# Transformer layer: gated convolution, latent attention, and routed experts

A Trainium2 kernel in Tile, and a series of changes to it. Each change is traced through the code, then its result is given.

The kernel runs one layer over 1088 token rows as nine row tiles: normalisation, a gated short convolution, latent attention with eight heads, and a top-two mixture of 32 experts with an overflow loop for experts that receive more than `CAP` rows. Most matrix products use fp32 operands split into a high part, copied on ScalarE, and a low part, usually subtracted on VectorE; `mm3` accumulates three products in PSUM. The projection loop `for i in range(NT + 3)` is a software pipeline that stores keys, queries and values in the DRAM tiles `knd`, `qnd` and `vd`, from which attention loads them per head or head pair. Outside the overflow loop, expert weights arrive through `w_dma` into tagged slots and are split into `weh` and `wel` tiles. The tile framework orders reads and writes of each tile by code order and hands out a tag's slots in the order of first writes.

## The inputs

The reference program's inputs, by name, type and shape:

~~~text
x_prompt: float32 [1, 1024, 1024]
x_sample: float32 [1, 64, 1024]
cache_kv_latent: float32 [1, 1, 128, 256]
cache_k_rope: float32 [1, 1, 128, 32]
state_conv: float32 [1, 1, 2, 512]
p_prompt: float32 [1, 1, 1024, 256]
p_sample: float32 [1, 1, 64, 256]
g_mix: float32 [1, 1024]
w_in: float32 [1, 1024, 4128]
g_cq: float32 [1, 256]
w_uq: float32 [1, 256, 768]
g_qn: float32 [1, 64]
g_qr: float32 [1, 32]
g_ckv: float32 [1, 256]
w_ukv: float32 [1, 256, 1024]
g_kn: float32 [1, 64]
g_kr: float32 [1, 32]
w_oa: float32 [1, 512, 1024]
conv_w: float32 [1, 3, 512]
w_oc: float32 [1, 512, 1024]
w_o: float32 [1, 1024, 1024]
g_ffn: float32 [1, 1024]
w_rg: float32 [1, 1024, 4]
b_rg: float32 [1, 4]
w_re: float32 [1, 1024, 32]
b_re: float32 [1, 32]
w1: float32 [1, 32, 1024, 256]
w3: float32 [1, 32, 1024, 256]
w2: float32 [1, 32, 256, 1024]
g_ple: float32 [1, 1024]
w_pg: float32 [1, 1024, 1024]
w_ple: float32 [1, 256, 1024]
~~~

## The kernel

This version passes the check below. Parts that the changes do not touch are left out, as marked.

~~~python
from contextlib import ExitStack
import concourse.bass as bass
import concourse.tile as tile
from concourse import mybir
from concourse._compat import with_exitstack
F32 = mybir.dt.float32
F32R = mybir.dt.float32r
BF16 = mybir.dt.bfloat16
I32 = mybir.dt.int32
AF = mybir.ActivationFunctionType
OP = mybir.AluOpType
AX = mybir.AxisListType
PSUM = bass.MemoryType.PSUM
T = 1088
NP = 1024
NS = 64
NT = 9
D = 1024
KD = 8
NH = 8
NK = 1216
NKP = 1280
EPS = 1e-6
SCALE = 96 ** -0.5
TB = 384
CH = ((0, 384), (384, 384), (768, 320))
TN = [128] * 8 + [64]
NE = 32
CAP = 96
NOV = 22
NOROW = 2200.0
A2 = 2 * T
DEEP = 5
@with_exitstack
def body(ctx, tc, a):
    nc = tc.nc
    def pool(name, bufs=1, side=None, space=None):
        kw = dict(name=name, bufs=bufs, reuse_waits="tile")
        if side:
            kw["side"] = side
        if space:
            kw["space"] = space
        return tc.tile_pool(**kw)
    def opened(*args, **kw):
        st = ExitStack()
        return st, st.enter_context(pool(*args, **kw))
    def hi(dst, src):
        nc.scalar.copy(dst, src)
    def lo(dst, src, h, eng=None):
        (eng or nc.vector).tensor_tensor(out=dst, in0=src, in1=h.bitcast(F32), op=OP.subtract)
    def mm3(ps, sh, sl, mh, ml, first, last):
        r = nc.tensor.matmul(ps, sh, mh, start=first, stop=False)
        nc.tensor.matmul(ps, sh, ml, start=False, stop=False)
        nc.tensor.matmul(ps, sl, mh, start=False, stop=last)
        return r
# ... lines 56 to 58 left out
    def load(p, shape, src, tag, bufs):
        raw = p.tile(shape, F32, name=tag + "_r", tag=tag + "_r", bufs=bufs)
        nc.sync.dma_start(raw, src)
        return raw
    def split(p, raw, shape, tag, bufs, eng=None):
        h = p.tile(shape, F32R, name=tag + "h", tag=tag + "h", bufs=bufs)
        l = p.tile(shape, F32R, name=tag + "l", tag=tag + "l", bufs=bufs)
        hi(h, raw)
        lo(l, raw, h[:], eng)
        return h, l
    def rstd(out, ss, scale, n):
        nc.gpsimd.tensor_scalar(out=out, in0=ss, scalar1=scale, scalar2=EPS, op0=OP.mult, op1=OP.add)
        nc.gpsimd.tensor_tensor(out=out, in0=out, in1=mhalf[:out.shape[0], :n], op=OP.pow)
    def rstd_c(out, ss, cvec, n):
        nc.gpsimd.tensor_tensor(out=out, in0=ss, in1=cvec, op=OP.mult)
        nc.gpsimd.tensor_scalar(out=out, in0=out, scalar1=1.0, scalar2=EPS, op0=OP.mult, op1=OP.add)
        nc.gpsimd.tensor_tensor(out=out, in0=out, in1=mhalf[:out.shape[0], :n], op=OP.pow)
    keep = ctx.enter_context(pool("keep"))
    ident = keep.tile([128, 128], F32, name="ident")
    mhalf = keep.tile([128, 16], F32, name="mhalf")
    nc.gpsimd.memset(mhalf, -0.5)
    dram = ctx.enter_context(tc.tile_pool(name="dram", bufs=1, space=bass.MemoryType.DRAM))
    gscr = dram.tile([2, 8, 128, T], F32, name="gscr")
    qnd = [dram.tile([4, 128, n, 192], F32, name=f"qnd{n}{j}") for j, n in enumerate((4, 4, 1))]
    knd = [dram.tile([4, 128, n, 128], F32, name=f"knd{n}{j}") for j, n in enumerate((4, 4, 2))]
    ycd = dram.tile([8, 128, T - TB], F32, name="ycd")
    wsd = dram.tile([16, 2, 128, KD * 128], F32, name="wsd")
    vd = dram.tile([NH, 128, 10, 128], F32, name="vd")
    x1d = dram.tile([T, D], F32, name="x1d")
    h2d = dram.tile([T, D], F32, name="h2d")
    Yd = dram.tile([A2, D], F32, name="Yd")
    psA, pb = opened("pb", bufs=8, space=PSUM)
    def bank():
        return pb.tile([128, 512], F32, name="bk", tag="bk")
    hbs, hbp = opened("hTB")
    hB = [hbp.tile([128, KD, T - TB + 64 * (n == "h")], F32R, name=f"hTB{n}") for n in "hl"]
    hs, hp = opened("hTA")
    hA = [hp.tile([128, KD, TB], F32R, name=f"hTA{n}") for n in "hl"]
    def hT(o, n):
        x, b = (hA, 0) if o < TB else (hB, TB)
        return x[0][:, :, o - b:o - b + n], x[1][:, :, o - b:o - b + n]
    def zT(o, n):
        return zTh[:, :, o:o + n], zTl[:, :, o:o + n]
    zs, zp = opened("z", side="right")
    zTh = zp.tile([128, 4, T], F32R, name="zTh")
    zTl = zp.tile([128, 4, T], F32R, name="zTl")
    ws, wp = opened("win", bufs=2, side="right")
    wraw = {}
    wsp = {}
    def g_load(g):
        wraw[g] = load(wp, [128, KD, 128], a["wing"][g], "w", 2)
    def g_split(g):
        wsp[g] = split(wp, wraw.pop(g), [128, KD, 128], "w", 2)
    def g_mm(ps, o, n, w, src, k0, k1, nk):
        xh, xl = src(o, n)
        r = [mm3(ps[:, :n], w[0][:, k], w[1][:, k], xh[:, k], xl[:, k], k == 0, k == nk - 1) for k in range(k0, k1)]
        return r[0]
    UW = T + 4
    def spans(o, n):
        return [(s, e, d) for s, e, d in ((o, min(o + n, NP), 0), (max(o, NP), o + n, 2)) if e > s]
    cs_, cp = opened("conv")
    stc = cp.tile([128, 4, 2], F32, name="stc")
    cw = cp.tile([128, 4, 3], F32, name="cw")
    cst = cp.tile([128, 4, 4], F32, name="cst")
    ct_t = {}
    def ev_c(ct):
        csb = cp.tile([128, T], F32, name="csb", bufs=1)
        ct_t["c", ct] = csb
        def f(ps, o, n):
            nc.scalar.copy(csb[:, o:o + n], ps[:, :n])
        return f
    def ev_x(ct):
        csb = ct_t["c", ct]
        u = cp.tile([128, UW], F32, name="u", bufs=1)
# ... lines 133 to 135 left out
        def f(ps, o, n):
            for s, e, d in spans(o, n):
                nc.vector.tensor_tensor(out=u[:, s + d + 2:e + d + 2], in0=csb[:, s:e], in1=ps[:, s - o:e - o],
                                        op=OP.mult)
            if o + n == T:
                nc.vector.tensor_copy(cst[:, ct, 0:2], u[:, 1024:1026])
                nc.vector.tensor_copy(cst[:, ct, 2:4], u[:, 1090:1092])
                cv = cp.tile([128, UW - 2], F32, name="cv", bufs=1)
                ct_t["v", ct] = cv
                nc.scalar.activation(cv, u[:, 0:UW - 2], AF.Copy, scale=cw[:, ct, 0:1])
                for k in (1, 2):
                    nc.vector.scalar_tensor_tensor(out=cv, in0=u[:, k:k + UW - 2], scalar=cw[:, ct, k:k + 1], in1=cv,
                                                   op0=OP.mult, op1=OP.add)
        return f
    def ev_b(ct):
        cv = ct_t["v", ct]
        zf = cp.tile([128, T], F32, name="zf", bufs=1)
        def f(ps, o, n):
            for s, e, d in spans(o, n):
                nc.vector.tensor_tensor(out=zf[:, s:e], in0=cv[:, s + d:e + d], in1=ps[:, s - o:e - o], op=OP.mult)
            hi(zTh[:, ct, o:o + n], zf[:, o:o + n])
            lo(zTl[:, ct, o:o + n], zf[:, o:o + n], zTh[:, ct, o:o + n])
# ... lines 158 to 160 left out
    grow = xp.tile([1, D], F32, name="grow")
    nc.scalar.dma_start(grow, a["gbig"][0:1, :])
    one1 = xp.tile([1, 128], F32, name="one1")
    nc.vector.memset(one1, 1.0)
    xt_, hx_, rs_ = {}, {}, {}
    def A0(i):
        xt_[i] = xp.tile([128, D], F32, name="xt", bufs=3)[:TN[i]]
        nc.sync.dma_start(xt_[i], a["x"][128 * i:128 * i + TN[i]])
    def A1(i):
        junk = xp.tile([128, D], F32, name="junk")[:TN[i]]
        ss = xp.tile([128, 1], F32, name="ss", bufs=3)[:TN[i]]
        nc.scalar.activation(junk, xt_[i], AF.Square, accum_out=ss)
        rs_[i] = xp.tile([128, 1], F32, name="rs", bufs=3)[:TN[i]]
        rstd(rs_[i], ss, 1.0 / D, 1)
    hb_ = {}
    def B(i):
        hx = xp.tile([128, D], F32, name="hx", bufs=2)[:TN[i]]
# ... lines 178 to 251 left out
    def ev_a(d):
        gm = gs_["p"].tile([128, TB], F32, name="gma")
        def f(ps, o, n):
            nc.scalar.activation(gm[:, o:o + n], ps[:, :n], AF.Sigmoid)
            if o + n == TB:
                nc.gpsimd.dma_start(gscr[1, d, :, 0:TB], gm)
        return f
    def ev_g(d):
        gm = gs_["p"].tile([128, T], F32, name="gmc")
        gm_t[d] = gm
        def f(ps, o, n):
            nc.scalar.activation(gm[:, o:o + n], ps[:, :n], AF.Sigmoid)
# ... lines 264 to 266 left out
        def f(ps, o, n):
            if o < TB:
                nc.vector.tensor_tensor(out=gm[:, o:o + n], in0=gm[:, o:o + n], in1=ps[:, :n], op=OP.mult)
            else:
                nc.vector.tensor_scalar(out=gm[:, o:o + n], in0=ps[:, :n], scalar1=0.5, scalar2=None, op0=OP.mult)
                if o + n == T:
                    nc.gpsimd.dma_start(gscr[0, d, :, 0:TB], gm[:, 0:TB])
                    nc.gpsimd.dma_start(ycd[d], gm[:, TB:])
# ... lines 275 to 335 left out
    kpe = lp.tile([32, NK], F32, name="kpe")
    gcol = lp.tile([64, 2], F32, name="gcol")
    qgain = lp.tile([96, 1], F32, name="qgain")
    gsm = lp.tile([128, 576], F32, name="gsm")
    gcq, gckv = gsm[:, 0:256], gsm[:, 256:512]
    gqr, gkr = gsm[:, 512:544], gsm[:, 544:576]
    cnorm = lp.tile([128, 32], F32, name="cnorm")
    rope = lp.tile([128, NT, 32], F32, name="rope")
    rq = lp.tile([128, NT, 64], F32, name="rq")
    rk = lp.tile([128, NT, 64], F32, name="rk")
    pl = lp.tile([128, 2, 128], F32, name="pl")
# ... lines 347 to 379 left out
    def L_stat(i):
        p1, p2 = st3[i]
        ss = lp.tile([128, 3], F32, name="ss3", bufs=2)
        cq = lp.tile([128, 256], F32, name="cq", bufs=2)
        ltk = lp.tile([128, 288], F32, name="ltk", bufs=2)
# ... lines 385 to 390 left out
        rs = lp.tile([128, 3], F32, name="rs3", bufs=2)
        rstd_c(rs, ss, cnorm[:, 16:19], 3)
        st3[i] += [rs, cq, ltk]
    def L_norm(i):
        p1, p2, rs, cq, ltk = st3[i]
        c0, n = 128 * i, TN[i]
        nc.vector.scalar_tensor_tensor(out=cq, in0=p1[:, 0:256], scalar=rs[:, 0:1], in1=gcq, op0=OP.mult, op1=OP.mult)
        nc.vector.scalar_tensor_tensor(out=ltk[:, 0:256], in0=p2[:, 0:256], scalar=rs[:, 1:2], in1=gckv,
                                       op0=OP.mult, op1=OP.mult)
        tk = lp.tile([128, 2, 32], F32, name="tk", bufs=2)
        for w2 in range(2):
            nc.vector.scalar_tensor_tensor(out=tk[:, w2], in0=p2[:, 256:288], scalar=rs[:, 2:3],
                                           in1=rk[:, i, 32 * w2:32 * w2 + 32], op0=OP.mult, op1=OP.mult)
        nc.vector.tensor_tensor(out=ltk[:, 256:272], in0=tk[:, 0, 0:16], in1=tk[:, 1, 16:32], op=OP.subtract)
        nc.vector.tensor_tensor(out=ltk[:, 272:288], in0=tk[:, 1, 0:16], in1=tk[:, 0, 16:32], op=OP.add)
        nc.sync.dma_start(a["o_lat"][c0:c0 + n], ltk[:n])
        st3[i] = [cq, ltk]
    def L_tr(i):
        cq, ltk = st3[i]
        ps, ps2 = bank(), bank()
        for j in range(2):
            nc.tensor.transpose(ps[:, 128 * j:128 * j + 128], cq[:, 128 * j:128 * j + 128], ident)
            nc.tensor.transpose(ps[:, 256 + 128 * j:384 + 128 * j], ltk[:, 128 * j:128 * j + 128], ident)
        nc.tensor.transpose(ps2[0:32, 0:128], ltk[:, 256:288], ident)
        st3[i] = [ps, ps2]
    def L_ev(i):
        ps, ps2 = st3.pop(i)
        c0, n = 128 * i, TN[i]
        v = ps.rearrange("p (j n) -> p j n", j=4)[:, :, 0:n]
        ch, th, tl = (lp.tile([128, 2, 128], F32R, name=nm, bufs=2) for nm in ("cqTh", "latTh", "latTl"))
        cl = lp.tile([128, 2, 128], F32R, name="cqTl", bufs=2) if n == 128 else None
        hi(ch[:, :, 0:n], v[:, 0:2])
        lo(cl if n == 128 else ch[:, :, n:], v[:, 0:2], ch[:, :, 0:n])
        hi(th[:, :, 0:n], v[:, 2:4])
        lo(tl[:, :, 0:n], v[:, 2:4], th[:, :, 0:n])
        if n < 128:
            hi(th[:, :, n:], pl[:, :, 0:128 - n])
            lo(tl[:, :, n:], pl[:, :, 0:128 - n], th[:, :, n:])
        cqT[i], latT[i] = (ch, cl), (th, tl)
        nc.scalar.copy(kpe[:, c0:c0 + n], ps2[0:32, 0:n])
    def L_past():
        th = lp.tile([128, 2, 128], F32R, name="latTh", bufs=2)
        hi(th[:, :, 0:64], pl[:, :, 64:128])
        lo(th[:, :, 64:128], pl[:, :, 64:128], th[:, :, 0:64])
        latT[9] = (th, None)
    def q_a(i):
        xh, xl = cqT.pop(i)
        qn = hwp.tile([128, NH, 96], F32, name="qn")
        ss = hwp.tile([128, 16], F32, name="ssq")
# ... lines 440 to 452 left out
        rs = hwp.tile([128, 16], F32, name="rsq")
        rstd_c(rs, ss, cnorm[:, 0:16], 16)
        st4["q", i] = (ps2, rs, qn)
    def q_b(i):
        ps2, rs, qn = st4.pop(("q", i))
        pe = hwp.tile([128, NH, 32], F32, name="pe", bufs=1)
# ... lines 459 to 464 left out
        tt = hwp.tile([128, 2, NH, 32], F32, name="tt", bufs=1)
# ... lines 466 to 471 left out
    def kv_a(i):
        xh, xl = latT.pop(i)
        kn = hwp.tile([128, NH, 64], F32, name="kn")
        V = hwp.tile([128, NH, 128], F32R, name="V", bufs=1)
        p2 = [bank(), bank()]
        for b in range(2):
            for k in range(2):
                wh, wl = (x[:, 512 * b:512 * b + 512] for x in wk[k])
                if i < 9:
                    mm3(p2[b], xh[:, k], xl[:, k], wh, wl, k == 0, k == 1)
                else:
                    mm2(p2[b], xh[:, k], wh, wl, k == 0, k == 1)
            if i == 9:
                fold(p2[b], kn.rearrange("p h c -> p (h c)"))
        nc.scalar.activation(kn.rearrange("p h c -> p (h c)"), p2[0], AF.Square)
        ss = hwp.tile([128, 8], F32, name="ssk")
        nc.vector.tensor_reduce(out=ss, in_=kn, axis=AX.X, op=OP.add)
        rs = hwp.tile([128, 8], F32, name="rsk")
        rstd(rs, ss, 1.0 / 64, 8)
        for par in range(2):
            src = p2[1].rearrange("p (j t c) -> p j t c", t=2, c=64)[:, :, par]
            vi = V.rearrange("p (j t) c -> p j t c", t=2)[:, :, par]
            vh = vi[:, :, 64 * par:64 * par + 64]
            hi(vh, src)
            lo(vi[:, :, 64 - 64 * par:128 - 64 * par], src, vh)
        nc.sync.dma_start(vd[:, :, i].rearrange("h p c -> p h c"), V.bitcast(F32))
        st4["k", i] = (p2[0], rs, kn)
    def kv_b(i):
        p, rs, kn = st4.pop(("k", i))
        nc.vector.tensor_tensor(out=kn, in0=p.rearrange("p (h c) -> p h c", h=8),
                                in1=rs[:, :, None].to_broadcast([128, NH, 64]), op=OP.mult)
        nc.sync.dma_start(knd[i // 4][:, :, i % 4].rearrange("q p c -> p q c"), kn.rearrange("p (q t) c -> p q (t c)", t=2))
    FCH = [c for c in CH if c[0] >= TB]
    fw, fps, psF = {}, {}, []
    def fg_load(j):
        if j < 16:
            fw[j] = [fgp.tile([128, KD, 128], F32R, name=f"fw{s}") for s in range(2)]
            for s in range(2):
                nc.gpsimd.dma_start(fw[j][s].rearrange("p k n -> p (k n)"), wsd[j, s])
    def fg_mm(j, c, k0):
        o, n = FCH[c]
        if k0 == 0:
            fps[j] = psF[0].tile([128, 512], F32, name="fg") if psF else bank()
            if j % 2:
                fw["y", j] = fgp.tile([128, 384], F32, name="fy", bufs=1)
                nc.sync.dma_start(fw["y", j][:, :n], ycd[j // 2, :, o - TB:o - TB + n])
        first = g_mm(fps[j], o, n, fw[j], hT, k0, k0 + 2, KD)
        if pace:
            tc.add_manual_dep(first.ins, pace[-1].name,
                              mybir.DependencyInfo(mybir.DependencyClass.Sync, mybir.DependencyReason.DATA),
                              reason="paced filling")
    def fg_ev(j, c):
        o, n = FCH[c]
        gt = fgp.tile([128, 384], F32, name="fgm")
# ... lines 526 to 539 left out
    def fill_n(n):
        for _ in range(n):
            if fill:
                fill.pop(0)()
    us, up = opened("wup", side="right")
    for nm, n, dst in (("wuq", 768, wu), ("wukv", 1024, wk)):
        for k in range(2):
            r = up.tile([128, 1024], F32, name="wup_r", tag="wup_r", bufs=1)
            nc.sync.dma_start(r[:, 0:n], a[nm][:, k])
            dst.append(split(up, r[:, 0:n], [128, n], f"{nm}{k}", 1))
    hws, hwp = opened("hw", bufs=2, side="right")
    kq, vv = {}, {}
    def kq_load(p, ta=0, tb=3):
        if ta == 0:
            kq[p] = (qk.tile([128, NT, 192], F32, name="qs_", bufs=1), qk.tile([128, 10, 128], F32, name="ks_", bufs=1))
        qs_, ks_ = kq[p]
        for t in range(ta, tb):
            k1, q1 = min(10, 4 * t + 4), min(NT, 4 * t + 4)
            nc.sync.dma_start(ks_[:, 4 * t:k1], knd[t][p])
            nc.sync.dma_start(qs_[:, 4 * t:q1], qnd[t][p])
    def v_load(h):
        vv[h] = qk.tile([128, 10, 128], F32R, name="vs_", bufs=2)
        nc.gpsimd.dma_start(vv[h], vd[h])
    def prep_k(h, t0, get=None):
        par = h % 2
        kn = kq[h // 2][1]
        nt = min(4, 10 - t0)
        ps = get() if get else pT.tile([128, 512], F32, name="tp")
        for t in range(nt):
            nc.tensor.transpose(ps[0:64, 128 * t:128 * t + 128], kn[:, t0 + t, 64 * par:64 * par + 64], ident)
        c = 128 * t0
        n = min(128 * nt, NK - c)
        hi(kTh[par][0:64, c:c + n], ps[0:64, :n])
        lo(kTl[par][0:64, c:c + n], ps[0:64, :n], kTh[par][0:64, c:c + n])
    def prep_q(h, t0, get=None):
        par = h % 2
        qn = kq[h // 2][0]
        nt = min(4, NT - t0)
        ps = get() if get else pT.tile([128, 512], F32, name="tp")
        for t in range(nt):
            nc.tensor.transpose(ps[0:96, 128 * t:128 * t + 128], qn[:, t0 + t, 96 * par:96 * par + 96], ident)
        c = 128 * t0
        n = min(128 * nt, T - c)
        nc.scalar.activation(qTh[par][0:96, c:c + n], ps[0:96, 0:n], AF.Copy, scale=qg)
        nc.vector.scalar_tensor_tensor(out=qTl[par][0:96, c:c + n], in0=ps[0:96, 0:n], scalar=qg,
                                       in1=qTh[par][0:96, c:c + n].bitcast(F32), op0=OP.mult, op1=OP.subtract)
    def preps(h):
        return [lambda t0=t0, f=f: f(h, t0) for t0 in ((0, 4, 8) if h else (8,)) for f in (prep_k, prep_q)]
    for i in range(NT + 3):
# ... lines 589 to 591 left out
        if i == NT - 1:
            gs_["q"].close()
            hs.close()
            fgs, fgp = opened("fgate", bufs=2)
            fg_load(0)
            qks, qk = opened("qk")
            kT = qk.tile([112, 4, NK], F32R, name="kT")
            qT = qk.tile([112, 4, T], F32R, name="qT")
            kTh, kTl, qTh, qTl = ([x[:, s + j] for j in range(2)] for x in (kT, qT) for s in (0, 2))
            qg = qk.tile([96, 1], F32, name="qg")
            nc.vector.tensor_copy(qg, qgain)
            nc.gpsimd.dma_start(kT[96:112], a["kmask"])
            nc.gpsimd.dma_start(qT[96:112], a["qmask"])
        if i == 2:
            L_past()
            kv_a(9)
            kv_b(9)
# ... lines 609 to 613 left out
        if i == NT + 1:
            for j in range(2):
                nc.scalar.copy(kTh[j][64:96, :], kpe)
                lo(kTl[j][64:96, :], kpe, kTh[j][64:96, :])
        if i >= 3:
            q_a(i - 3)
            kv_a(i - 3)
            q_b(i - 3)
            kv_b(i - 3)
        if i == NT + 1:
            kq_load(0, 0, 2)
        if i >= NT:
            fill_n(4)
        if i == NT + 2:
            kq_load(0, 2, 3)
            for t0 in (0, 4):
                prep_k(0, t0, bank)
                prep_q(0, t0, bank)
# ... lines 632 to 635 left out
    lat.close()
    ats, aop = opened("ao", side="right")
    aT = [aop.tile([128, T], F32, name=f"aT{j}") for j in range(4)]
    pps, pp = opened("pp", bufs=2, side="right")
    psS = ExitStack()
    pS = psS.enter_context(pool("psS", bufs=2, space=PSUM))
    pT = psS.enter_context(pool("psT", bufs=2, space=PSUM))
    pO = psS.enter_context(pool("psO", bufs=1, space=PSUM))
    psF.append(psS.enter_context(pool("psF", bufs=1, space=PSUM)))
    UN = []
# ... lines 646 to 650 left out
    def geo(i):
        if i < 8:
            return 0, 128 * (i + 1), 128 * i, 0
        return NP, 192, 960, 64
    def u_S(u):
        h, i = UN[u]
# ... lines 657 to 660 left out
        ps = pS.tile([128, 2, 512], F32, name="S")
# ... lines 662 to 667 left out
    def u_max(u):
        s, nch, nk = un[u]
        nm = pp.tile([128, 1], F32, name="nm", bufs=6)
        nc.vector.tensor_reduce(out=nm, in_=s, axis=AX.XY, op=OP.max, negate=True)
        un[u].append(nm)
    def u_exp(u):
        s, nch, nk, nm = un[u]
        P = pp.tile([128, 1024], F32, name="P", bufs=4)
        sm = pp.tile([128, 1], F32, name="sm", bufs=6)
        nc.scalar.activation(P[:, :nk].rearrange("p (c w) -> p c w", c=nch), s, AF.Exp, bias=nm, accum_out=sm)
        un[u] = [P, nk, sm]
    def u_norm(u):
        P, nk, sm = un[u]
        ri = pp.tile([128, 1], F32, name="ri", bufs=6)
# ... lines 682 to 684 left out
    def u_T(u):
        h, i = UN[u]
        P, nk, _ = un.pop(u)
        if i == 8 or i % 2 == 0:
            z = "B" if i in (0, 8) or (i == 2 and h) else "A"
            px["cur"] = [pp.tile([128, 8 if z == "A" else 4, 256], F32R, name=nm_ + z, bufs=1) for nm_ in ("Ph", "Pl")]
        X = px["cur"]
# ... lines 692 to 695 left out
        for t0 in range(0, nt, 4):
            m = min(4, nt - t0)
            ps = pT.tile([128, 512], F32, name="tp")
# ... lines 699 to 712 left out
    def u_PV(u):
# ... lines 714 to 716 left out
        X = px.pop(u)
        po = pO.tile([128, 256], F32, name="po")
# ... lines 719 to 724 left out
        else:
# ... lines 726 to 730 left out
            c0, n = 128 * (i - 1), 256
        return h, po, c0, n
    def u_out(h, po, c0, n):
        j, par = divmod(h, 2)
        g = slice(64 * par, 64 * par + 64)
        o = slice(64 - 64 * par, 128 - 64 * par)
        tmp = pp.tile([128, 256], F32, name="otmp", bufs=1)
        nc.scalar.copy(tmp[g, :n], po[o, :n])
        nc.vector.tensor_tensor(out=aT[j][g, c0:c0 + n], in0=tmp[g, :n], in1=po[g, :n], op=OP.add)
    todo = []
    v_load(0)
    v_load(1)
    for f in preps(0):
        f()
    NU = len(UN)
    ET = mybir.EngineType
# ... lines 747 to 781 left out
    tab = ptab.tile([128, 64], F32, name="tab")
    fxs, fx = opened("flex")
    NHL, NY = 6, 3
    def slot(j, shape, dt, name):
        return (fx if j < 24 else fx2[0]).tile(shape, dt, name=name, tag=f"fx{j}", bufs=1)
    fx2 = []
    EP = ((0, 1), (2, 3), (8, 9), (6, 7), (4, 5))
    MCH = ((0, 384), (384, 384), (768, 320))
    mT = [[slot(3 * (2 * (i // 3) + s) + i % 3, [128, KD, 128], F32R, f"mT{i}{s}") for s in range(2 - (i == 8))]
          for i in range(NT)]
    eraw, wsl = {}, {}
    wdma = []
    def w_dma(dst, src, eng=nc.sync):
        r = eng.dma_start(dst, src)
        if len(wdma) >= DEEP:
            tc.add_manual_dep(r.ins, wdma[-DEEP].name,
                              mybir.DependencyInfo(mybir.DependencyClass.Sync, mybir.DependencyReason.DATA),
                              reason="bounded queue")
        wdma.append(r.ins)
    def e_load(e, js=range(6)):
        for j in js:
            r = slot(3 * EP[e % len(EP)][j // 3] + j % 3, [128, 1024], F32, "eraw")
            w_dma(r, a["we"][e, j])
            eraw[e, j] = r
    ys, yp = opened("ya", bufs=2)
    aTh, aTl = [], []
    for j in range(4):
        aTh.append(yp.tile([128, T], F32R, name=f"aTh{j}", bufs=1))
        aTl.append(yp.tile([128, T], F32R, name=f"aTl{j}", bufs=1))
    st6 = {}
    def y_load(d):
        st6["r", d] = load(yp, [128, 4, 128], a["woa"][:, d], "woa", 2)
        for s in range(2):
            st6["g", d, s] = load(yp, [128, T], gscr[s, d], "gm", 4)
# ... lines 816 to 835 left out
    lg = lgp.tile([128, NT, 36], F32, name="lg")
    brt = lgp.tile([128, 36], F32, name="brt")
    gates = lgp.tile([128, 2, NT], F32, name="gates")
    gm = lgp.tile([128, NT], F32, name="gm")
    m1 = lgp.tile([128, NT, 4], F32, name="m1")
    m2 = lgp.tile([128, NT, 4], F32, name="m2")
    goh = lgp.tile([128, NT, 4], F32, name="goh")
    idx = lgp.tile([128, 2, NE], I32, name="idx")
    ovi = lgp.tile([1, 24], I32, name="ovi")
    c1 = lgp.tile([128, 164], F32, name="c1")
    c2 = lgp.tile([128, 5, NT], F32, name="c2")
    gplc = lgp.tile([128, KD], F32, name="gplc")
    M = lgp.tile([128, 2, NT, 32], BF16, name="M")
    rnk = lgp.tile([128, 2, NT], F32, name="rnk")
    slr = lgp.tile([128, 2, NT], F32, name="slr")
    mcf = lgp.tile([128, 32], BF16, name="mcf")
    trib = lgp.tile([128, 128], BF16, name="trib")
    oneb = lgp.tile([128, 128], BF16, name="oneb")
# ... lines 854 to 896 left out
    fx2.append(fx2s.enter_context(pool("flex2")))
    xs2, xp2 = opened("xw")
    wbs, wbp = opened("woB")
    gffn = xp2.tile([128, D], F32, name="gffn")
    x1_, rs_, h2_, hb6, prt = {}, {}, {}, {}, {}
    def o_load(i):
        x1_[i] = (wbp if i == 6 else xp2).tile([128, D], F32, name="x1", bufs=1 if i == 6 else 2)
        nc.sync.dma_start(x1_[i][:TN[i]], a["x"][128 * i:128 * i + TN[i]])
    o_load(0)
    o_load(1)
    wr = xp2.tile([128, KD, 36], F32, name="wrt")
    gcf = xp2.tile([128, KD], F32, name="gcf")
# ... lines 909 to 912 left out
    wrs = xp2.tile([128, KD, 2, 36], F32R, name="wrs")
    nc.vector.tensor_copy(wrs[:, :, 0], wr)
    lo(wrs[:, :, 1], wr, wrs[:, :, 0])
    id2 = xp2.tile([72, 36], F32, name="id2")
    nc.vector.tensor_tensor(out=id2, in0=ident[0:72, 0:36], in1=ident[0:72, 36:72], op=OP.add)
    tri = xp2.tile([128, 128], F32, name="tri")
    nc.sync.dma_start(tri, a["tri"])
    nc.vector.tensor_copy(trib, tri)
    pso = {}
    def o_mm(i, b, fill):
        ps = pso[i, b] = bank()
        for k in range(KD):
            wh, wl = wo[k][b]
            if i < 8:
                mm3(ps, mT[i][0][:, k], mT[i][1][:, k], wh, wl, k == 0, k == KD - 1)
            else:
                mm2(ps, mT[i][0][:, k], wh, wl, k == 0, k == KD - 1)
            for f, *args in fill.get(k, ()):
                f(*args)
    def o_add(i, b):
        ps = pso.pop((i, b))
        x1 = x1_[i]
        c = slice(512 * b, 512 * b + 512)
        n = TN[i]
        for o in range(0, 128, n):
            nc.vector.tensor_tensor(out=x1[:n, c], in0=x1[:n, c], in1=ps[o:o + n], op=OP.add)
    def o_sq(i):
        h2 = xp2.tile([128, D], F32, name="h2", bufs=1)
        ss = xp2.tile([128, 1], F32, name="ss4", bufs=2)
        n = TN[i]
        nc.scalar.activation(h2[:n], x1_[i][:n], AF.Square, accum_out=ss[:n])
        rs_[i] = xp2.tile([128, 1], F32, name="rs4", bufs=2)
        rstd(rs_[i][:n], ss[:n], 1.0 / D, 1)
        h2_[i] = h2
    def o_h2(i):
        x1, h2 = x1_[i], h2_.pop(i)
        r0, n = 128 * i, TN[i]
        nc.vector.scalar_tensor_tensor(out=h2[:n], in0=x1[:n], scalar=rs_[i][:n], in1=gffn[:n], op0=OP.mult,
                                       op1=OP.mult)
        nc.sync.dma_start(h2d[r0:r0 + n], h2[:n])
        nc.sync.dma_start(x1d[r0:r0 + n], x1[:n])
    def o_tr(i, b):
        if b == 0:
            hb6[i] = [xp2.tile([128, KD, 128], F32R, name=f"h2T{x}", bufs=1) for x in "hl"]
# ... lines 957 to 964 left out
    def o_rt(i, k0, k1):
# ... lines 966 to 973 left out
        if k1 == KD:
            lgT = xp2.tile([72, 128], F32, name="lgT")
            nc.scalar.copy(lgT[:, 0:n], prt.pop(i)[0:72, 0:n])
            prt[i] = lgT
    def o_lg(i):
        ps, n = bank(), TN[i]
        nc.tensor.matmul(ps[:n, 0:36], prt.pop(i)[:, 0:n], id2, start=True, stop=True)
        nc.vector.scalar_tensor_tensor(out=lg[:n, i], in0=ps[:n, 0:36], scalar=rs_.pop(i)[:n], in1=brt[:n],
                                       op0=OP.mult, op1=OP.add)
    V_ = nc.vector
# ... lines 984 to 986 left out
    ORD = [0, 1, 2, 3, 4, 5, 8, 6, 7]
    def small(name, *sh, dt=F32, bufs=2):
        return xp2.tile([128] + list(sh), dt, name=name, bufs=bufs)
    def g4(x):
        return x[:, :, None].to_broadcast([128, 4, 8])
    ed = edesc[:, None, :].to_broadcast([128, 4, 8])
    def route1(i):
        gl = lg[:, i, 0:4]
        el = lg[:, i, 4:36].rearrange("p (g e) -> p g e", g=4)
        d1, d2, oh1, oh2, es2 = (small(n, 4, 8, bufs=1) for n in ("d1", "d2", "oh1", "oh2", "es2"))
        wg, wm = small("wg", 4), small("wm", 1)
        wm1, wm2 = small("wm1", 4), small("wm2", 4)
        V_.tensor_reduce(out=m1[:, i], in_=el, axis=AX.X, op=OP.max)
        V_.tensor_reduce(out=gm[:, i:i + 1], in_=gl, axis=AX.X, op=OP.max)
        V_.tensor_tensor(out=d1, in0=el, in1=g4(m1[:, i]), op=OP.is_ge)
        V_.scalar_tensor_tensor(out=wg, in0=gl, scalar=gm[:, i:i + 1], in1=gdesc, op0=OP.is_ge, op1=OP.mult)
        V_.tensor_tensor(out=d1, in0=d1, in1=ed, op=OP.mult)
        V_.tensor_reduce(out=wm, in_=wg, axis=AX.X, op=OP.max)
        V_.tensor_reduce(out=wm1, in_=d1, axis=AX.X, op=OP.max)
        V_.tensor_scalar(out=goh[:, i], in0=gdesc, scalar1=wm, scalar2=val[:, i:i + 1], op0=OP.is_equal, op1=OP.mult)
        V_.tensor_tensor(out=oh1, in0=ed, in1=g4(wm1), op=OP.is_equal)
        V_.scalar_tensor_tensor(out=es2, in0=oh1, scalar=-1e30, in1=el, op0=OP.mult, op1=OP.add)
        V_.tensor_tensor(out=M[:, 0, i].rearrange("p (g e) -> p g e", g=4), in0=oh1, in1=g4(goh[:, i]), op=OP.mult)
        V_.tensor_reduce(out=m2[:, i], in_=es2, axis=AX.X, op=OP.max)
        V_.tensor_tensor(out=d2, in0=es2, in1=g4(m2[:, i]), op=OP.is_ge)
        V_.tensor_tensor(out=d2, in0=d2, in1=ed, op=OP.mult)
        V_.tensor_reduce(out=wm2, in_=d2, axis=AX.X, op=OP.max)
        V_.tensor_tensor(out=oh2, in0=ed, in1=g4(wm2), op=OP.is_equal)
        V_.tensor_tensor(out=M[:, 1, i].rearrange("p (g e) -> p g e", g=4), in0=oh2, in1=g4(goh[:, i]), op=OP.mult)
        ms = small("ms", 32, dt=BF16)
        V_.tensor_tensor(out=ms, in0=M[:, 0, i], in1=M[:, 1, i], op=OP.add)
        mss[i] = ms
        r = ORD.index(i)
        mc = mcf if r == NT - 1 else small("mc", 32, dt=BF16, bufs=3)
        br = small("br", 2, 2, 32, dt=F32R, bufs=1)
        V_.tensor_tensor(out=br, in0=M[:, :, i, None, :].to_broadcast([128, 2, 2, 32]),
                         in1=tok4[:, :, :, i, None].to_broadcast([128, 2, 2, 32]), op=OP.mult)
        prk[i] = br
        if i == 0:
            V_.tensor_copy(mc, ms)
        else:
            V_.tensor_tensor(out=mc, in0=MCs[r], in1=ms, op=OP.add)
        MCs[r + 1] = mc
    def route2(i):
        ps = bank()
        if i:
            nc.tensor.matmul(ps[:, 0:32], oneb, MCs[ORD.index(i)], start=True, stop=False)
        nc.tensor.matmul(ps[:, 0:32], trib, mss[i], start=i == 0, stop=True)
        pr = small("pr", 2, 32)
        V_.tensor_tensor(out=pr, in0=M[:, :, i], in1=ps[:, None, 0:32].to_broadcast([128, 2, 32]), op=OP.mult)
        V_.tensor_reduce(out=rnk[:, :, i], in_=pr, axis=AX.X, op=OP.add)
        am = small("am", 2, CAP, dt=F32R, bufs=1)
        for k in range(2):
            V_.tensor_scalar(out=am[:, k], in0=rid[:, 0:CAP], scalar1=rnk[:, k, i:i + 1], scalar2=None,
                             op0=OP.is_equal)
        prk[i] = (am, prk[i])
    def route3(i):
        am, br = prk.pop(i)
        for k in range(2):
            nc.tensor.matmul(tab[:CAP], am[:, k], br[:, k].rearrange("p s e -> p (s e)"), start=(i == 0 and k == 0),
                             stop=(i == ORD[-1] and k == 1), skip_group_check=True)
    ET = mybir.EngineType
# ... lines 1049 to 1073 left out
    e_load(1, (2, 5))
    o_mm(7, 0, {5: [(route2, 5)]})
    o_add(7, 0)
    o_mm(8, 0, {0: [(route3, 5)]})
    o_add(8, 0)
    e_load(3)
    o_mm(8, 1, {6: [(o_tr, 8, 0)]})
    o_add(8, 1)
    o_sq(8)
    o_mm(6, 1, {1: [(o_tr, 8, 1), (o_h2, 8)], 3: [(o_rt, 8, 0, 8)],
                5: [(o_lg, 8), (route1, 8)], 6: [(o_tr, 6, 0)]})
    o_add(6, 1)
    o_sq(6)
    e_load(4, (2, 5, 0, 3))
    o_mm(7, 1, {1: [(o_tr, 6, 1), (o_h2, 6)], 2: [(route2, 8)], 3: [(o_rt, 6, 0, 8)], 4: [(route3, 8)],
                5: [(o_lg, 6), (route1, 6)], 6: [(o_tr, 7, 0)]})
    o_add(7, 1)
    o_sq(7)
    wbs.close()
    was.close()
    whs, whp = opened("ewhl", side="right")
    wpx = {}
    def wpx_get(q):
        if q not in wpx:
            wpx[q] = slot(9 + q, [128, 1024], F32R, "wpx")
        return wpx[q]
    def e_hi(e, j):
        if e == NE and j >= NHL:
            q = 2 * (j - NHL)
            h, l = wpx_get(q), wpx_get(q + 1)
        else:
            h = whp.tile([128, 1024], F32R, name="weh", bufs=NHL)
            l = whp.tile([128, 1024], F32R, name="wel", bufs=NHL)
        raw = eraw[e, j]
        if e == NE:
            nc.scalar.activation(h, raw, AF.Copy, scale=gplc[:, j:j + 1])
        else:
            hi(h, raw)
        wsl[e, j] = (h, l, raw)
    def e_lo(e, j, eng=None):
        h, l, raw = wsl[e, j]
        if e == NE:
            nc.vector.scalar_tensor_tensor(out=l, in0=raw, scalar=gplc[:, j:j + 1], in1=h.bitcast(F32), op0=OP.mult,
                                           op1=OP.subtract)
        else:
            lo(l, raw, h, eng)
        wsl[e, j] = (h, l)
# ... lines 1121 to 1123 left out
    e_load(4, (1, 4))
    o_tr(7, 1)
    o_h2(7)
    e_hi(0, 0)
    e_lo(0, 0, nc.gpsimd)
    o_rt(7, 0, 8)
    route2(6)
    o_lg(7)
    route3(6)
    route1(7)
    for j in range(1, 6):
        e_hi(0, j)
    e_lo(0, 1, nc.gpsimd)
    route2(7)
    route3(7)
    V_.tensor_scalar(out=idx[:CAP].rearrange("p s e -> p (s e)"), in0=tab[:CAP], scalar1=NOROW, scalar2=None, op0=OP.add)
    xs2.close()
    xgs_, xgp = opened("xg")
    xT, ab, act, aT2, yy = {}, {}, {}, {}, {}
    xgs = [xgp.tile([128, D], F32, name=f"xg{j}", bufs=1) for j in range(3)]
    def gather(buf, col):
        nc.gpsimd.indirect_dma_start(out=buf, out_offset=None, in_=h2d[:, :],
                                     in_offset=bass.IndirectOffsetOnAxis(ap=col, axis=0),
                                     bounds_check=T - 1, oob_is_err=False)
    def x_tr(e, buf, b, p, n):
        xTh = p.tile([128, 4, n], F32R, name=f"xTh{b}", bufs=1)
        xTl = p.tile([128, 4, n], F32R, name=f"xTl{b}", bufs=1)
        ps = bank()
        for j in range(4):
            k = 4 * b + j
            nc.tensor.transpose(ps[:, 128 * j:128 * j + n], buf[:n, 128 * k:128 * k + 128], ident[:n, :n])
        v = ps.rearrange("p (j n) -> p j n", j=4)[:, :, 0:n]
        hi(xTh[:, :, 0:n], v)
        lo(xTl[:, :, 0:n], v, xTh[:, :, 0:n])
        xT[e, b] = (xTh, xTl)
# ... lines 1159 to 1166 left out
    def act_(e, p, n):
        sa = p.tile([128, 256], F32, name="sa", bufs=1)
# ... lines 1169 to 1172 left out
    def a_tr(e, p, n):
# ... lines 1174 to 1177 left out
        ath = p.tile([128, 2, n], F32R, name="ath", bufs=1)
        atl = p.tile([128, 2, n], F32R, name="atl", bufs=1)
# ... lines 1180 to 1183 left out
    def w2_mm(e, b, p, n):
        if b == 0:
            yy[e] = p.tile([128, D], F32, name="y", bufs=NY)
# ... lines 1187 to 1193 left out
    def scatter(buf, col):
        nc.gpsimd.indirect_dma_start(out=Yd[:, :], out_offset=bass.IndirectOffsetOnAxis(ap=col, axis=0), in_=buf,
                                     in_offset=None, bounds_check=A2 - 1, oob_is_err=False)
    for e in range(3):
        nc.gpsimd.memset(xgs[e], 0.0)
        gather(xgs[e][:CAP], idx[:CAP, 0, e:e + 1])
    for j in range(2, 6):
        e_lo(0, j)
    e_load(5)
    order.close()
    eps_, ep = opened("moe", bufs=2)
    x_tr(0, xgs[0], 0, ep, CAP)
    x_tr(0, xgs[0], 1, ep, CAP)
    scr, pos = ep.tile([128, D], F32, name="y", bufs=NY), [0]
    def small2(*sh, dt=F32):
        n = 1
        for d in sh:
            n *= d
        n = n // 2 if dt == BF16 else n
        v = scr[:, pos[0]:pos[0] + n]
        pos[0] += n
        v = v if dt == F32 else v.bitcast(dt)
        return v if len(sh) == 1 else v.rearrange("p (a b) -> p a b", b=sh[1])
# ... lines 1217 to 1230 left out
    def overflow_counts():
# ... lines 1232 to 1258 left out
        V_.scalar_tensor_tensor(out=slr, in0=slr, scalar=128.0, in1=rnk, op0=OP.mult, op1=OP.add)
        V_.tensor_scalar(out=slr, in0=slr, scalar1=float(1 - CAP), scalar2=None, op0=OP.add)
        V_.scalar_tensor_tensor(out=slr, in0=rnk, scalar=float(CAP), in1=slr, op0=OP.is_ge, op1=OP.mult)
        V_.tensor_scalar(out=slr, in0=slr, scalar1=-1.0, scalar2=None, op0=OP.add)
    gate_values()
    overflow_counts()
    PL = {}
    plo = {}
    XS = ((2, 5, 8), (20, None, None), (0, 1, 6), (7, 3, 4), (21, 22, 23), (18, 19, None), (2, 5, 8), (20, None, None),
          (0, 1, 6))
    def pl_load(j):
        for k in range(2):
            PL["r", j, k] = slot((24, 27)[j] + k, [128, 1024], F32, "plr")
            w_dma(PL["r", j, k], a[("pT", "wple")[j]][:, k, 0:1024])
        if j == 0:
            PL["r8"] = slot(26, [128, 2, 64], F32, "plr8")
# ... lines 1275 to 1363 left out
    gs = op_.tile([128, 2], I32, name="gs")
    bs = op_.tile([128, 1], F32, name="bs")
    nc.vector.memset(bs, 0.0)
    with tc.For_i(0, nov, 1) as i:
        ev = nc.values_load(ovi[0:1, bass.ds(i + 1, 1)], engines=(mybir.EngineType.SP,), min_val=0, max_val=NE - 1,
                            skip_runtime_bounds_check_because="bounded by a minimum on the chip")
        xgo = op_.tile([128, D], F32, name="xgo", tag="xyo")
        nc.gpsimd.memset(xgo, 0.0)
        rb = op_.tile([128, 128], F32, name="rb")
# ... lines 1373 to 1375 left out
        for k in range(2):
            for t in range(NT):
                am = op_.tile([128, 128], F32, name="amo", bufs=1)
                V_.tensor_scalar(out=am, in0=rb, scalar1=slr[:, k, t:t + 1], scalar2=None, op0=OP.is_equal)
                nc.tensor.matmul(ps[:, 0:2], am, tok4[:, k, :, t], start=(k == 0 and t == 0),
                                 stop=(k == 1 and t == NT - 1))
        V_.tensor_scalar(out=gs, in0=ps[:, 0:2], scalar1=NOROW, scalar2=None, op0=OP.add)
        gather(xgo, gs[:, 0:1])
        for b in range(2):
            x_tr("o", xgo, b, op_, 128)
        ab["o"] = bank()
        for k in range(KD):
            r = load(op_, [128, 512],
                     a["we"][bass.ds(ev, 1), k // 2, :, 512 * (k % 2):512 * (k % 2) + 512].rearrange("o p n -> p (o n)"),
                     "ov", 1)
            wh, wl_ = split(op_, r, [128, 512], "ovs", 1)
            h, l = xT["o", k // 4]
            mm3(ab["o"], h[:, k % 4], l[:, k % 4], wh, wl_, k == 0, k == KD - 1)
        act_("o", op_, 128)
        a_tr("o", op_, 128)
        yo = op_.tile([128, D], F32, name="yo", tag="xyo")
        h, l = aT2["o"]
        pso = [bank(), bank()]
        for j in range(2):
            for b in range(2):
                c = slice(512 * b, 512 * b + 512)
                r = load(op_, [128, 512], a["we"][bass.ds(ev, 1), 4 + j, :, c].rearrange("o p n -> p (o n)"), "ov", 1)
                wh, wl_ = split(op_, r, [128, 512], "ovs", 1)
                mm3(pso[b], h[:, j], l[:, j], wh, wl_, j == 0, j == 1)
        for b in range(2):
# ... lines 1406 to 1408 left out
    XY = {}
    def f_x(i, p=None):
        XY[i] = [fp.tile([128, D], F32, name=f"xy{k}{i % 2}") if q is None else slot(q, [128, D], F32, "xy")
# ... lines 1412 to 1415 left out
    hT3 = [[fp.tile([128, KD, 128], F32R, name=f"hT3{n}") for n in "hl"],
           [wpx_get(q).rearrange("p (k n) -> p k n", k=KD) for q in (4, 5)]]
    F = {}
# ... lines 1419 to 1422 left out
    def f_comb(i):
# ... lines 1424 to 1428 left out
        ss = fp.tile([128, 1], F32, name="ss5", bufs=2)[:n]
        nc.scalar.activation(y0, x2, AF.Square, accum_out=ss)
        rs = fp.tile([128, 1], F32, name="rs5", bufs=4)[:n]
# ... lines 1432 to 1447 left out
    def f_mm(i, c0, n):
# ... lines 1449 to 1459 left out
        sg = fp.tile([128, 512], F32, name="sg", bufs=2)[:m, :n]
# ... lines 1461 to 1465 left out
        nc.vector.tensor_tensor(out=x2[:, c], in0=sg, in1=x2[:, c], op=OP.add)
    def f_out(i, c=slice(0, D), eng=nc.gpsimd):
        r0, n = 128 * i, TN[i]
        eng.dma_start(a["o_y"][r0:r0 + n, c], XY[i][0][:n, c])
# ... lines 1470 to 1507 left out
def pack(inp):
    import numpy as np
    f = lambda n: np.asarray(inp[n])
    A = {}
# ... lines 1512 to 1535 left out
    A["gbig"] = np.stack([f("g_mix")[0], f("g_ffn")[0]])
    A["gsm"] = np.concatenate([f(n)[0] for n in ("g_cq", "g_ckv", "g_qr", "g_kr", "b_rg", "b_re")])[None]
    A["gcol"] = np.stack([f("g_qn")[0], f("g_kn")[0]], 1)
    A["gffnT"] = np.ascontiguousarray(f("g_ffn")[0].reshape(8, 128).T)
    A["gpleT"] = np.ascontiguousarray(f("g_ple")[0].reshape(8, 128).T)
    A["wr"] = kp(np.concatenate([f("w_rg")[0], f("w_re")[0]], 1))
    w13 = np.concatenate([f("w1")[0], f("w3")[0]], 2).reshape(32, 8, 128, 512).transpose(0, 2, 1, 3)
    w2 = f("w2")[0].reshape(32, 2, 128, 1024).transpose(0, 2, 1, 3)
    we = np.concatenate([w13.reshape(32, 128, 4096), w2.reshape(32, 128, 2048)], 2)
    A["we"] = np.ascontiguousarray(we.reshape(32, 128, 6, 1024).transpose(0, 2, 1, 3))
    A["wpg"] = kp(f("w_pg")[0])
    A["wple"] = kp(f("w_ple")[0])
    p = np.concatenate([f("p_prompt")[0, 0], f("p_sample")[0, 0]], 0)
    A["pT"] = kp(np.ascontiguousarray(p.T))
    inv = (1.0 / (np.float32(10000.0) ** (np.arange(0, 32, 2, dtype=np.float32) / np.float32(32)))).astype(np.float32)
    pos = np.concatenate([np.arange(1024), 128 + np.arange(64)]).astype(np.float32)
    ang = pos[:, None] * inv[None]
    cs = np.concatenate([np.cos(ang), np.sin(ang)], 1).astype(np.float32)
    A["rope"] = np.ascontiguousarray(np.concatenate([cs, cs[:64]]).reshape(NT, 128, 32).transpose(1, 0, 2))
    A["ident"] = np.eye(128, dtype=np.float32)
# ... lines 1556 to 1584 left out
OUTS = {"o_y": (T, D), "o_lat": (T, 288), "o_conv": (128, 4, 4)}
def kernel(**inputs):
# ... lines 1587 to 1592 left out
    for name, v in arrays.items():
        v = np.ascontiguousarray(v)
        feed[f"in_{name}_dram"] = v
        aps[name] = nc.dram_tensor(f"in_{name}_dram", v.shape, mybir.dt.from_np(v.dtype), kind="ExternalInput").ap()
    for name, shape in OUTS.items():
        aps[name] = nc.dram_tensor(f"{name}_dram", shape, F32, kind="ExternalOutput").ap()
# ... lines 1599 to 1609 left out
~~~

## The check

Each version is built for the chip and then run in the instruction-level simulator with its race detector on. The run must end, and the outputs must be finite and agree with the reference within bounds. A version can fail by a data race (a PSUM bank conflict among them), a semaphore race, a deadlock, NaN or inf, wrong values, a read of memory that it has not written, or a refusal by the build. The simulator fills memory that was never written with NaN and refuses most reads of bytes that still belong to an earlier tile. Tile gives a tile its slot at its first write; tiles of one tag take their slots in the order in which the code first writes them, while other ready work may be reordered; a deadlock over slots is found when the kernel is built.

## Change 1, to the kernel above

~~~diff
--- before.py
+++ after.py
@@ -642,6 +642,31 @@
     pT = psS.enter_context(pool("psT", bufs=2, space=PSUM))
     pO = psS.enter_context(pool("psO", bufs=1, space=PSUM))
     psF.append(psS.enter_context(pool("psF", bufs=1, space=PSUM)))
+    def prep_k(h, t0):
+        par = h % 2
+        kn = kq[h // 2][1]
+        nt = min(4, 10 - t0)
+        ps = pT.tile([128, 512], F32, name="tp")
+        for t in range(nt):
+            nc.tensor.transpose(ps[0:64, 128 * t:128 * t + 128], kn[:, t0 + t, 64 * par:64 * par + 64], ident)
+        c = 128 * t0
+        n = min(128 * nt, NK - c)
+        hi(kTh[par][0:64, c:c + n], ps[0:64, :n])
+        lo(kTl[par][0:64, c:c + n], ps[0:64, :n], kTh[par][0:64, c:c + n])
+    def prep_q(h, t0):
+        par = h % 2
+        qn = kq[h // 2][0]
+        nt = min(4, NT - t0)
+        ps = pT.tile([128, 512], F32, name="tp")
+        for t in range(nt):
+            nc.tensor.transpose(ps[0:96, 128 * t:128 * t + 128], qn[:, t0 + t, 96 * par:96 * par + 96], ident)
+        c = 128 * t0
+        n = min(128 * nt, T - c)
+        nc.scalar.activation(qTh[par][0:96, c:c + n], ps[0:96, 0:n], AF.Copy, scale=qg)
+        nc.vector.scalar_tensor_tensor(out=qTl[par][0:96, c:c + n], in0=ps[0:96, 0:n], scalar=qg,
+                                       in1=qTh[par][0:96, c:c + n].bitcast(F32), op0=OP.mult, op1=OP.subtract)
+    def preps(h):
+        return [lambda t0=t0, f=f: f(h, t0) for t0 in (0, 4, 8) for f in (prep_k, prep_q)]
     UN = []
     for h in range(NH):
         for p in (3, 0, 2, 1) if h else (0, 1, 2, 3):
@@ -738,6 +763,7 @@
         nc.scalar.copy(tmp[g, :n], po[o, :n])
         nc.vector.tensor_tensor(out=aT[j][g, c0:c0 + n], in0=tmp[g, :n], in1=po[g, :n], op=OP.add)
     todo = []
+    kq_load(0)
     v_load(0)
     v_load(1)
     for f in preps(0):
~~~

The change redefines `prep_k`, `prep_q` and `preps` after the attention PSUM pools open, with all six steps for every head, and calls `kq_load(0)` again before them. Two things are to be checked: whether the first `qs_` and `ks_` tiles release their single slots before the second load writes, and whether the repeated writes of `kTh`, `kTl`, `qTh` and `qTl` precede head 0's score matmuls.

The first pair is written by `kq_load(0, 0, 2)` at i = 10 and `kq_load(0, 2, 3)` at i = 11. Its readers are `prep_k` and `prep_q` at t0 = 0 and 4, sixteen transposes into `bank` tiles, all inside the loop and independent of any later load. The second `kq_load(0)` makes new `qs_` and `ks_` tiles with `bufs=1`, whose first DMAs wait for those loads and transposes. Both slots come free, and `kq[0]` then names a pair filled with 4 + 4 + 2 and 4 + 4 + 1 columns.

The loop steps write columns 0 to 1023 of `kTh[0]`, `kTl[0]`, `qTh[0]` and `qTl[0]`. The new `preps(0)` repeats them from the same `knd` and `qnd` data and adds columns up to 1216 and 1088. `prep_k` stays in rows 0:64, so the `kpe` rows 64:96 survive. The calls `for f in preps(0):` stand before `NU = len(UN)`, so score matmuls are ordered behind the last writes. The pools there hold 4 + 2 + 1 + 1 = 8 PSUM banks.

Verdict: it passes the check.

Result: the version passed the check.

## Change 2, to the kernel above

~~~diff
--- before.py
+++ after.py
@@ -549,42 +549,17 @@
             dst.append(split(up, r[:, 0:n], [128, n], f"{nm}{k}", 1))
     hws, hwp = opened("hw", bufs=2, side="right")
     kq, vv = {}, {}
-    def kq_load(p, ta=0, tb=3):
-        if ta == 0:
-            kq[p] = (qk.tile([128, NT, 192], F32, name="qs_", bufs=1), qk.tile([128, 10, 128], F32, name="ks_", bufs=1))
-        qs_, ks_ = kq[p]
-        for t in range(ta, tb):
+    def kq_load(p):
+        qs_ = qk.tile([128, NT, 192], F32, name="qs_", bufs=1)
+        ks_ = qk.tile([128, 10, 128], F32, name="ks_", bufs=1)
+        for t in range(3):
             k1, q1 = min(10, 4 * t + 4), min(NT, 4 * t + 4)
             nc.sync.dma_start(ks_[:, 4 * t:k1], knd[t][p])
             nc.sync.dma_start(qs_[:, 4 * t:q1], qnd[t][p])
+        kq[p] = (qs_, ks_)
     def v_load(h):
         vv[h] = qk.tile([128, 10, 128], F32R, name="vs_", bufs=2)
         nc.gpsimd.dma_start(vv[h], vd[h])
-    def prep_k(h, t0, get=None):
-        par = h % 2
-        kn = kq[h // 2][1]
-        nt = min(4, 10 - t0)
-        ps = get() if get else pT.tile([128, 512], F32, name="tp")
-        for t in range(nt):
-            nc.tensor.transpose(ps[0:64, 128 * t:128 * t + 128], kn[:, t0 + t, 64 * par:64 * par + 64], ident)
-        c = 128 * t0
-        n = min(128 * nt, NK - c)
-        hi(kTh[par][0:64, c:c + n], ps[0:64, :n])
-        lo(kTl[par][0:64, c:c + n], ps[0:64, :n], kTh[par][0:64, c:c + n])
-    def prep_q(h, t0, get=None):
-        par = h % 2
-        qn = kq[h // 2][0]
-        nt = min(4, NT - t0)
-        ps = get() if get else pT.tile([128, 512], F32, name="tp")
-        for t in range(nt):
-            nc.tensor.transpose(ps[0:96, 128 * t:128 * t + 128], qn[:, t0 + t, 96 * par:96 * par + 96], ident)
-        c = 128 * t0
-        n = min(128 * nt, T - c)
-        nc.scalar.activation(qTh[par][0:96, c:c + n], ps[0:96, 0:n], AF.Copy, scale=qg)
-        nc.vector.scalar_tensor_tensor(out=qTl[par][0:96, c:c + n], in0=ps[0:96, 0:n], scalar=qg,
-                                       in1=qTh[par][0:96, c:c + n].bitcast(F32), op0=OP.mult, op1=OP.subtract)
-    def preps(h):
-        return [lambda t0=t0, f=f: f(h, t0) for t0 in ((0, 4, 8) if h else (8,)) for f in (prep_k, prep_q)]
     for i in range(NT + 3):
         if i < NT:
             L_mm(i)
@@ -602,16 +577,13 @@
             nc.vector.tensor_copy(qg, qgain)
             nc.gpsimd.dma_start(kT[96:112], a["kmask"])
             nc.gpsimd.dma_start(qT[96:112], a["qmask"])
-        if i == 2:
-            L_past()
-            kv_a(9)
-            kv_b(9)
         if 1 <= i <= NT:
             L_norm(i - 1)
         if 2 <= i <= NT + 1:
             L_tr(i - 2)
             L_ev(i - 2)
         if i == NT + 1:
+            L_past()
             for j in range(2):
                 nc.scalar.copy(kTh[j][64:96, :], kpe)
                 lo(kTl[j][64:96, :], kpe, kTh[j][64:96, :])
@@ -620,15 +592,10 @@
             kv_a(i - 3)
             q_b(i - 3)
             kv_b(i - 3)
-        if i == NT + 1:
-            kq_load(0, 0, 2)
         if i >= NT:
             fill_n(4)
-        if i == NT + 2:
-            kq_load(0, 2, 3)
-            for t0 in (0, 4):
-                prep_k(0, t0, bank)
-                prep_q(0, t0, bank)
+    kv_a(9)
+    kv_b(9)
     fill_n(4)
     psA.close()
     hws.close()
@@ -642,6 +609,31 @@
     pT = psS.enter_context(pool("psT", bufs=2, space=PSUM))
     pO = psS.enter_context(pool("psO", bufs=1, space=PSUM))
     psF.append(psS.enter_context(pool("psF", bufs=1, space=PSUM)))
+    def prep_k(h, t0):
+        par = h % 2
+        kn = kq[h // 2][1]
+        nt = min(4, 10 - t0)
+        ps = pT.tile([128, 512], F32, name="tp")
+        for t in range(nt):
+            nc.tensor.transpose(ps[0:64, 128 * t:128 * t + 128], kn[:, t0 + t, 64 * par:64 * par + 64], ident)
+        c = 128 * t0
+        n = min(128 * nt, NK - c)
+        hi(kTh[par][0:64, c:c + n], ps[0:64, :n])
+        lo(kTl[par][0:64, c:c + n], ps[0:64, :n], kTh[par][0:64, c:c + n])
+    def prep_q(h, t0):
+        par = h % 2
+        qn = kq[h // 2][0]
+        nt = min(4, NT - t0)
+        ps = pT.tile([128, 512], F32, name="tp")
+        for t in range(nt):
+            nc.tensor.transpose(ps[0:96, 128 * t:128 * t + 128], qn[:, t0 + t, 96 * par:96 * par + 96], ident)
+        c = 128 * t0
+        n = min(128 * nt, T - c)
+        nc.scalar.activation(qTh[par][0:96, c:c + n], ps[0:96, 0:n], AF.Copy, scale=qg)
+        nc.vector.scalar_tensor_tensor(out=qTl[par][0:96, c:c + n], in0=ps[0:96, 0:n], scalar=qg,
+                                       in1=qTh[par][0:96, c:c + n].bitcast(F32), op0=OP.mult, op1=OP.subtract)
+    def preps(h):
+        return [lambda t0=t0, f=f: f(h, t0) for t0 in (0, 4, 8) for f in (prep_k, prep_q)]
     UN = []
     for h in range(NH):
         for p in (3, 0, 2, 1) if h else (0, 1, 2, 3):
@@ -738,6 +730,7 @@
         nc.scalar.copy(tmp[g, :n], po[o, :n])
         nc.vector.tensor_tensor(out=aT[j][g, c0:c0 + n], in0=tmp[g, :n], in1=po[g, :n], op=OP.add)
     todo = []
+    kq_load(0)
     v_load(0)
     v_load(1)
     for f in preps(0):
~~~

The change moves `L_past` to `i == NT + 1`, `kv_a(9)` and `kv_b(9)` behind the loop, and head 0's load and preps behind the attention pools. Two things are to be checked: whether `L_past` can get one of the two `latTh` slots from work that does not depend on it, and whether `knd`, `qnd` and `vd` are complete when `kq_load(0)` and `v_load` read them.

`L_ev` makes nine `latTh` tiles and `L_past` the tenth, on two slots. At i = 10 `L_ev(8)` takes the slot that `kv_a(6)` gave back at i = 9, and `L_past` follows while tiles 7 and 8 hold both slots. Tile 7 is read by `kv_a(7)`, later in the same pass. That call needs its own `latTh` and `latTl` tiles and two `bk` tiles. `L_past` takes no `bk` tile, and `kv_a(9)`, whose `bk` tiles do depend on it, stands behind the loop and after `kv_a(8)`. The matmuls of `kv_a(7)` can run while the copy in `L_past` waits, and they free its slot.

The loop runs `q_b` and `kv_b` for tiles 0 to 8; `kv_a(9)` and `kv_b(9)` then store column 9 of `vd` and `knd[2][:, :, 1]`, before `psA.close()` and `hws.close()`. `kq_load(0)` and both `v_load` calls stand after all of them, so each load waits for the stores to complete. The six steps of `preps(0)` then cover all ten key tiles and nine query tiles.

Verdict: it passes the check.

Result: the version passed the check.

## Change 3, to the kernel above

~~~diff
--- before.py
+++ after.py
@@ -611,6 +611,10 @@
         if 2 <= i <= NT + 1:
             L_tr(i - 2)
             L_ev(i - 2)
+        if i == 3:
+            L_past()
+            kv_a(9)
+            kv_b(9)
         if i == NT + 1:
             for j in range(2):
                 nc.scalar.copy(kTh[j][64:96, :], kpe)
~~~

The change runs `L_past`, `kv_a(9)` and `kv_b(9)` a second time, at `i == 3` after `L_ev(1)`. Two things are to be checked: whether the second past `latTh` tile can get one of two slots without waiting for work whose `bk` tiles follow those of `kv_a(9)`, and whether the repeated stores to column 9 of `vd` and its `knd` counterpart are ordered and equal.

The block at i = 2 stays, so its past tile is the first `latTh` and `L_ev(0)` makes the second. At i = 3 `L_ev(1)` takes the slot that the first `kv_a(9)` gave back. The added `L_past` then needs a slot while token tiles 0 and 1 hold both. Their readers are `kv_a(0)`, later in this pass, and `kv_a(1)` at i = 4.

The added `kv_a(9)` takes `p2 = [bank(), bank()]`, and the matmuls that first write these `bk` tiles read the waiting `latTh`. The `p2` tiles of `kv_a(0)` carry the same tag and come later in the code. Tiles of one tag are first written in code order, so `kv_a(0)` cannot start, however many of the eight `bk` slots are free. The past tile waits for `kv_a(0)`, `kv_a(0)` waits for the `bk` tiles of `kv_a(9)`, and those wait for the past tile: neither `latTh` slot comes free again. Filling that takes `bank()` queues behind the same tiles.

The repeated stores to column 9 and `knd[2][:, :, 1]` derive from the same `pl`, are equal and would be ordered; they are never reached.

Verdict: it deadlocks.

Result: the version deadlocked.

~~~text
DeadlockException: Deadlock detected!
Tile fy_4056 (needed by I-4057, InstDMACopy from kernel.py::517) is waiting for a slot of tag 'fy' (without tag= or offset=, a tile's tag is its name) of pool 'fgate' (bufs=1); all of that tag's slots are held by fy_3991.
Tile fw0_4005 (needed by I-4007, InstDMACopy from kernel.py::510) is waiting for a slot of tag 'fw0' (without tag= or offset=, a tile's tag is its name) of pool 'fgate' (bufs=2); all of that tag's slots are held by fw0_3584, fw0_3786.
Tile fw1_4006 (needed by I-4008, InstDMACopy from kernel.py::510) is waiting for a slot of tag 'fw1' (without tag= or offset=, a tile's tag is its name) of pool 'fgate' (bufs=2); all of that tag's slots are held by fw1_3585, fw1_3787.
[cut]
~~~

## Change 4, to the kernel above

~~~diff
--- before.py
+++ after.py
@@ -602,15 +602,15 @@
             nc.vector.tensor_copy(qg, qgain)
             nc.gpsimd.dma_start(kT[96:112], a["kmask"])
             nc.gpsimd.dma_start(qT[96:112], a["qmask"])
-        if i == 2:
-            L_past()
-            kv_a(9)
-            kv_b(9)
         if 1 <= i <= NT:
             L_norm(i - 1)
         if 2 <= i <= NT + 1:
             L_tr(i - 2)
             L_ev(i - 2)
+        if i == 3:
+            L_past()
+            kv_a(9)
+            kv_b(9)
         if i == NT + 1:
             for j in range(2):
                 nc.scalar.copy(kTh[j][64:96, :], kpe)
@@ -622,6 +622,8 @@
             kv_b(i - 3)
         if i == NT + 1:
             kq_load(0, 0, 2)
+            v_load(0)
+            v_load(1)
         if i >= NT:
             fill_n(4)
         if i == NT + 2:
@@ -738,8 +740,6 @@
         nc.scalar.copy(tmp[g, :n], po[o, :n])
         nc.vector.tensor_tensor(out=aT[j][g, c0:c0 + n], in0=tmp[g, :n], in1=po[g, :n], op=OP.add)
     todo = []
-    v_load(0)
-    v_load(1)
     for f in preps(0):
         f()
     NU = len(UN)
~~~

The change moves the past block from `i == 2` to `i == 3`, after `L_ev(1)`, and moves `v_load(0)` and `v_load(1)` into the loop at `i == NT + 1`. Two things are to be checked: whether `L_past` gets a `latTh` slot without waiting for work whose `bk` tiles follow those of `kv_a(9)`, and whether all ten columns of `vd` are written before the loads read them.

With the block gone from i = 2, `L_ev(0)` makes the first `latTh` tile there and `L_ev(1)` the second at i = 3. `L_past` follows and asks for a third while `bufs=2`. Tile 0 is read by `kv_a(0)`, which stands later in the pass at i = 3, and tile 1 by `kv_a(1)` at i = 4.

Between them stands `kv_a(9)`, whose `p2 = [bank(), bank()]` tiles are first written by matmuls that read the past tile. The `bk` tiles of `kv_a(0)` come after these in the code, and one tag's tiles are first written in that order. So the past tile waits for a slot from `kv_a(0)`, `kv_a(0)` waits for `kv_a(9)` to write its `bk` tiles, and `kv_a(9)` waits for the past tile. Neither `latTh` slot is released, and the build ends there.

The moved loads are a second fault. At i = 10 columns 0 to 7 and 9 of `vd` precede them, but `kv_a(8)` stores column 8 at i = 11, and `vv` would keep the unwritten column. The slot circle is met first, because it is found before any load is simulated.

Verdict: it deadlocks.

Result: the version deadlocked.

~~~text
DeadlockException: Deadlock detected!
Tile fy_4028 (needed by I-4029, InstDMACopy from kernel.py::517) is waiting for a slot of tag 'fy' (without tag= or offset=, a tile's tag is its name) of pool 'fgate' (bufs=1); all of that tag's slots are held by fy_3963.
Tile fw0_3977 (needed by I-3979, InstDMACopy from kernel.py::510) is waiting for a slot of tag 'fw0' (without tag= or offset=, a tile's tag is its name) of pool 'fgate' (bufs=2); all of that tag's slots are held by fw0_3552, fw0_3754.
Tile fw1_3978 (needed by I-3980, InstDMACopy from kernel.py::510) is waiting for a slot of tag 'fw1' (without tag= or offset=, a tile's tag is its name) of pool 'fgate' (bufs=2); all of that tag's slots are held by fw1_3553, fw1_3755.
[cut]
~~~
